# Hybrid attention and state-space block with Winograd-form feed-forward products

A Trainium2 kernel in Tile, and a series of changes to it. Each change is traced through the code, then its result is given.

The kernel runs one transformer block on 16 meta tokens and 1024 sequence tokens: normalisation, projections, attention heads, a state-space branch, an output projection, and a feed-forward part. Most weights and activations are split into a high and a low F32R half, so most fp32 products become three TensorE matmuls accumulated in PSUM; VectorE, ScalarE and GpSimd form the splits, sums and activations. Both feed-forward matrices are cut into 2x2 blocks and multiplied with seven block products in Winograd's form: `Quad` handles the up projection, and `mix` stores B11, B21, B22, T1 = B12 - B11, T2 = B22 - T1, T3 = B22 - B12 and T4 = B21 - T2 in DRAM. `ffn_down` keeps all 22 `w_down` tiles in `wd`, runs its seven products over the 11 values of `f`, and sums them in `u`, `v`, `w` and `h`. Every tile comes from a tagged pool, and the accesses recorded on each tile order its readers and writers.

## The inputs

The reference program's inputs, by name, type and shape:

~~~text
x: float32 [1, 1024, 1024]
meta_tokens: float32 [16, 1024]
norm1_g: float32 [1, 1024]
w_in: float32 [1, 1024, 4096]
ssm_a_re: float32 [1, 32, 64]
ssm_a_im: float32 [1, 32, 64]
ssm_log_dt: float32 [1, 32]
ssm_b_re: float32 [1, 32, 64, 16]
ssm_b_im: float32 [1, 32, 64, 16]
ssm_c_re: float32 [1, 32, 16, 64]
ssm_c_im: float32 [1, 32, 16, 64]
ssm_d: float32 [1, 32, 16]
ssm_glu_w: float32 [1, 512, 512]
ssm_glu_b: float32 [1, 512]
q_norm_g: float32 [1, 64]
k_norm_g: float32 [1, 64]
lam_q1: float32 [1, 64]
lam_k1: float32 [1, 64]
lam_q2: float32 [1, 64]
lam_k2: float32 [1, 64]
subln_g: float32 [1, 128]
w_ssm_out: float32 [1, 512, 1024]
w_att_out: float32 [1, 512, 1024]
w_o: float32 [1, 1024, 1024]
norm2_g: float32 [1, 1024]
w_up: float32 [1, 1024, 5632]
conv_w: float32 [1, 3, 2816]
conv_b: float32 [1, 2816]
w_down: float32 [1, 2816, 1024]
~~~

## The kernel

This version passes the check below. Parts that the changes do not touch are left out, as marked.

~~~python
import math
import numpy as np
import concourse.bass as bass
import concourse.tile as tile
from concourse import mybir
F32 = mybir.dt.float32
F32R = mybir.dt.float32r
I32 = mybir.dt.int32
AF = mybir.ActivationFunctionType
ALU = mybir.AluOpType
AX = mybir.AxisListType
D = 1024
NM = 16
SEQ = 1024
T = NM + SEQ
OFF = 14
T2 = T - OFF
H = 4
NG = 32
GB = 8
CH = 8
NJ = T // CH
DFF = 2816
NF = DFF // 128
EPS = 1e-6
LAM_INIT = 0.8 - 0.6
MAGIC = 12582912.0
C_T = [(0, 348), (348, 346), (694, 346)]
C_U = [(0, 352), (352, 344), (696, 344)]
C_Y = [(8, 344), (352, 344), (696, 344)]
C_2 = [(0, 342), (342, 342), (684, 342)]
HW = 514
NQ = NF // 2
FILL_US = 30.0
F_A, F_C, BOUND, GAP, GAP_T, START = 0.2, 0.2, 0.8, 0.8, 1.8, 16.0
PRE = 9.0
WARM = 8
LAG = 2
POOL_FROM = 3
YGATE = 14
GAP_V = 1.5
NEWTON, NORM_SCALE = (1.0, -2.0, 16.0), -8192.0
GELU_CUTS = 2
LN_EXP = "natural_log_exp_and_others"
TCARGS = {"schedule_with_timeline_sim": True}
PAR = {}
# ... lines 47 to 51 left out
NPAR = _o
SPAR = {"are": (0, NG), "aim": (NG, 2 * NG), "ldt": (2 * NG, 3 * NG), "sgn": (3 * NG, 3 * NG + 1)}
NSPAR = 3 * NG + 1
BUFS = {"raw": 2, "hi": 3, "lo": 3, "t": 5, "c": 8, "R": 2, "A": 16,
# ... lines 56 to 58 left out
PBUFS = ({"mm": 4, "t": 3, "q": 1}, {"mm": 3, "s": 2, "t": 2, "o": 1}, {"mm": 6, "t": 2}, {"mm": 8})
class Pool:
    def __init__(self, tc, bufs, name, **kw):
        self.pool = tc.alloc_tile_pool(name=name, bufs=1, reuse_waits="tile", **kw)
        self.bufs = bufs
    def tile(self, shape, dt, tag=None, name=None):
        tag = tag or name
        return self.pool.tile(shape, dt, tag=tag, name=name or tag, bufs=self.bufs.get(tag, 1))
    def release(self):
        self.pool.release()
class Block:
    def __init__(self, tc, a, out, tap):
        self.tc, self.nc, self.a, self.out, self.tap = tc, tc.nc, a, out, tap
        self.later = []
        self.nw = self.nar = 0
    def tt(self, out, in0, in1, op, eng=None):
        (eng or self.nc.vector).tensor_tensor(out=out, in0=in0, in1=in1, op=op)
    def ts(self, out, in0, s1, op0, s2=None, op1=None, eng=None):
        if op1 is None:
            (eng or self.nc.vector).tensor_scalar(out=out, in0=in0, scalar1=s1, scalar2=None, op0=op0)
        else:
            (eng or self.nc.vector).tensor_scalar(out=out, in0=in0, scalar1=s1, scalar2=s2, op0=op0, op1=op1)
    def stt(self, out, in0, s, in1, op0, op1):
        self.nc.vector.scalar_tensor_tensor(out=out, in0=in0, scalar=s, in1=in1, op0=op0, op1=op1)
    def act(self, out, in_, func, **kw):
        self.nc.scalar.activation(out, in_, func, **kw)
    def row(self, tag="t", dt=F32, n=T, name=None, pool=None):
        return (pool or self.tmp).tile([128, n], dt, tag=tag, name=name or tag)
    def splitter(self, i):
        return self.nc.gpsimd if i >= POOL_FROM else None
    def load_w(self, ap, eng=None):
        nc = self.nc
        raw = self.wp.tile([128, 8, 128], F32, tag="raw", name="wraw")
        nc.sync.dma_start(out=raw, in_=ap)
        hi = self.wp.tile([128, 8, 128], F32R, tag="hi", name="whi")
        self.act(hi, raw, AF.Copy)
        lo = self.wp.tile([128, 8, 128], F32R, tag="lo", name="wlo")
        self.tt(lo, raw, hi.bitcast(F32), ALU.subtract, eng=eng)
        return hi, lo
    def mm3(self, ps, terms):
        n = 3 * len(terms)
        i = 0
        for wh, wl, bh, bl in terms:
            for w, b in ((wh, bh), (wh, bl), (wl, bh)):
                self.nc.tensor.matmul(out=ps, lhsT=w, rhs=b, start=(i == 0), stop=(i == n - 1))
                i += 1
    def psum(self, tag, shape, name=None):
        return self.pp.tile(shape, F32, tag=tag, name=name or ("ps_" + tag))
    def split(self, src, hi, lo, scale=None):
        if scale is None:
            self.act(hi, src, AF.Copy)
            self.tt(lo, src, hi.bitcast(F32), ALU.subtract)
        else:
            self.act(hi, src, AF.Copy, scale=scale)
            self.stt(lo, src, scale, hi.bitcast(F32), ALU.mult, ALU.subtract)
    def rms_row(self, acc, n, e_row=None):
        r = self.rowp.tile([128, T], F32, tag="R", name="R")
        v, y, u = self.row(n=n, name="rms_v"), self.row(n=n, name="rms_y"), self.row(n=n, name="rms_u")
        for c0, cn in (C_T if n == T else C_2):
            cs = slice(c0, c0 + cn)
            ps = self.psum("mm", [128, cn], name="rms")
            self.nc.tensor.matmul(out=ps, lhsT=self.ones, rhs=acc[:, cs], start=True, stop=True)
            self.ts(v[:, cs], ps, 1.0 / D, ALU.mult, EPS, ALU.add)
            self.act(y[:, cs], v[:, cs], AF.Ln)
# ... lines 123 to 126 left out
            self.ts(r[:, cs], u[:, cs], -0.5, ALU.mult)
        if e_row is not None:
            self.ts(e_row, v, EPS, ALU.mult)
        return r
    def lin(self, jobs, tag="mm", late=0):
        tiles = []
        n = len(jobs[0][1])
        for (c0, cn), _ in jobs:
            tiles.append(self.psum(tag, [128, cn]))
        parts = [range(0, n - late), range(n - late, n)] if late else [range(n)]
        for part in parts:
            for ps, (_, terms) in zip(tiles, jobs):
                for k in part:
                    self.mm3_term(ps, terms[k], k == 0, k == n - 1)
        return tiles
    def mm3_term(self, ps, term, first, last):
        wh, wl, bh, bl = term
        for i, (w, b) in enumerate(((wh, bh), (wh, bl), (wl, bh))):
            self.nc.tensor.matmul(out=ps, lhsT=w, rhs=b, start=first and i == 0, stop=last and i == 2)
    def build(self):
        nc, tc, a = self.nc, self.tc, self.a
        if True:
            P = lambda name, bufs=BUFS, **kw: Pool(tc, bufs, name, **kw)
            cst = self.cst = P("cst")
            self.dr = P("dr", space=bass.MemoryType.DRAM)
            self.wp = P("w")
            self.rowp = P("rows")
            self.tmp = P("tmp")
            self.A = P("A")
            par = cst.tile([128, NPAR], F32, name="par")
            self.par = par
            self.p = {k: par[:, s:e] for k, (s, e) in PAR.items()}
            self.ident = cst.tile([128, 128], F32, name="ident")
            self.ones = cst.tile([128, 128], F32, name="ones")
            nc.vector.memset(self.ones, 1.0)
            self.blk = cst.tile([128, 128], F32, name="blk")
            nc.vector.memset(self.blk, 0.0)
            nc.vector.memset(self.blk[0:64, 0:64], 1.0)
            nc.vector.memset(self.blk[64:128, 64:128], 1.0)
            d = lambda name, shape: self.dr.tile(shape, F32, name=name)
            self.d_qkv = [d(f"d_qkv{i}", [128, T]) for i in range(12)]
            self.d_gate = [d(f"d_gate{i}", [128, T2]) for i in range(16)]
            self.d_u = [d(f"d_u{i}", [GB, 16, CH, NJ]) for i in range(4)]
            self.d_y = [d(f"d_y{i}", [CH, 16, GB, NJ]) for i in range(4)]
            self.d_m1 = [d(f"d_m1{i}", [128, T2]) for i in range(8)]
            self.d_o = [d(f"d_o{i}", [128, T2]) for i in range(H)]
            self.d_h2 = [d(f"d_h2{i}", [128, SEQ]) for i in range(8)]
            self.d_act = [d(f"d_act{i}", [128, SEQ]) for i in range(NF)]
            self.d_t2, self.d_t3, self.d_t4 = ([d(f"d_t{n}{i}", [128, SEQ // 2]) for i in range(NQ)] for n in (2, 3, 4))
            x0 = self.x0 = P("X0", {})
            self.pp = P("ps0", {"mm": 8}, space=bass.MemoryType.PSUM)
# ... lines 178 to 221 left out
            self.ffn_down()
            for z in (x, self.pp, self.A, self.tmp, self.rowp, self.wp, self.dr, self.cst):
                z.release()
    def start(self):
# ... lines 226 to 230 left out
        for _ in range(WARM):
            nc.tensor.matmul(out=warm, lhsT=self.ones, rhs=self.ones, start=True, stop=True)
        for _ in range(2):
            ws.append([self.wp.tile([128, 8, 128], t, tag=n, name="w" + n) for t, n in ((F32, "raw"), (F32R, "hi"), (F32R, "lo"))])
        def weights(i, k0, k1):
            raw, hi, lo = (z[:, k0:k1] for z in ws[i])
            nc.sync.dma_start(out=raw, in_=a["w_in"][i][:, k0:k1])
            self.split(raw, hi, lo)
        for k in range(8):
            raw = self.x0.tile([128, T], F32, name=f"hraw{k}")
            hi = self.A.tile([128, T], F32R, tag="A", name="hhi")
            lo = self.A.tile([128, T], F32R, tag="A", name="hlo")
# ... lines 243 to 269 left out
        accs = [self.x0.tile([128, T], F32, name=f"acc{i}") for i in range(2)]
# ... lines 271 to 276 left out
        self.E1 = self.rowp.tile([128, T], F32, tag="R", name="E1")
# ... lines 278 to 282 left out
    def proj(self, cb, c0, cn, w):
        ps = self.psum("mm", [128, cn])
        self.mm3(ps, [(w[0][:, k], w[1][:, k], self.h_hi[k][:, c0:c0 + cn], self.h_lo[k][:, c0:c0 + cn])
                      for k in range(8)])
        return ps
    def u_block(self, i):
        w = self.load_w(self.a["w_in"][i])
        self.u_evict(i, [self.proj(i, c0, cn, w) for c0, cn in C_U])
    def u_evict(self, i, tiles):
        u = self.tmp.tile([128, CH, NJ], F32, tag="t", name="u")
        for ps, (c0, cn) in zip(tiles, C_U):
            j0, j1 = c0 // CH, (c0 + cn) // CH
            self.tt(u[:, :, j0:j1].rearrange("p t j -> p j t"),
                    ps.rearrange("p (j t) -> p j t", t=CH),
                    self.R1[:, c0:c0 + cn].rearrange("p (j t) -> p j t", t=CH), ALU.mult)
        self.nc.sync.dma_start(out=self.d_u[i].rearrange("g c t j -> (g c) t j"), in_=u)
        self.tap(f"u{i}", u.rearrange("p t j -> p (t j)"))
    def qk_block(self, h, qk):
# ... lines 301 to 303 left out
        ck = lambda nm: self.x.tile([128, 348], F32, tag="c", name=nm)
# ... lines 305 to 326 left out
    def run_later(self):
        for f in self.later:
            f()
        self.later = []
    def v_block(self, h):
        w = self.load_w(self.a["w_in"][12 + h])
        x = self.row(name="vrow")
        for c0, cn in C_T:
            ps = self.proj(12 + h, c0, cn, w)
            self.run_later()
            self.tt(x[:, c0:c0 + cn], ps, self.R1[:, c0:c0 + cn], ALU.mult)
        self.nc.sync.dma_start(out=self.d_qkv[3 * h + 2], in_=x)
        self.tap(f"v{h}", x)
    def fill_lin(self, jobs, tiles=None, late=0, outer=False):
        tiles = [] if tiles is None else tiles
        tiles += [None] * len(jobs)
# ... lines 343 to 366 left out
            def evict(ps, c0, cn):
                self.tt(x[:, c0:c0 + cn], ps, self.R1[:, c0 + OFF:c0 + OFF + cn], ALU.mult)
# ... lines 369 to 382 left out
    def fillers(self):
        yield from self.gates()
        yield from self.glu_and_out()
    def exp_small(self, x, n, pool, want_em1=None):
        nc = self.nc
        t = lambda nm: pool.tile([128, n], F32, tag="sm", name=nm)
# ... lines 389 to 398 left out
        s = pool.tile([128, n], I32, tag="sm", name="ex_s")
        self.ts(s, k, 127.0, ALU.add, 8388608.0, ALU.mult)
        sf = s.bitcast(F32)
        e = pool.tile([128, n], F32, tag="sm2", name="ex_e")
# ... lines 403 to 408 left out
    def small_params(self):
        p, cst = self.p, self.cst
        lam = p["lam"].rearrange("p (a d) -> p a d", a=4)
        pr = self.x0.tile([128, 2, 64], F32, name="lampr")
        self.tt(pr[:, 0], lam[:, 0], lam[:, 1], ALU.mult)
        self.tt(pr[:, 1], lam[:, 2], lam[:, 3], ALU.mult)
        s = cst.tile([128, 2], F32, name="lams")
        self.nc.vector.tensor_reduce(out=s, in_=pr, axis=AX.X, op=ALU.add)
        e = self.exp_small(s, 2, cst)
        self.neglam = cst.tile([128, 1], F32, name="neglam")
        self.tt(self.neglam, e[:, 1:2], e[:, 0:1], ALU.subtract)
        self.ts(self.neglam, self.neglam, -LAM_INIT, ALU.add)
        self.gq = cst.tile([128, 1], F32, name="gq")
        self.ts(self.gq, p["qg"], -0.5 * 64 ** -0.5, ALU.mult)
        self.gk = cst.tile([128, 1], F32, name="gk")
        self.ts(self.gk, p["kg"], -0.5, ALU.mult)
        self.gs = cst.tile([128, 1], F32, name="gs")
        self.ts(self.gs, p["sg"], (1.0 - LAM_INIT) / NORM_SCALE, ALU.mult)
        self.glub = cst.tile([128, 4], F32, name="glub2")
        self.ts(self.glub, p["glub"], 0.5, ALU.mult)
        self.g2 = cst.tile([128, 8], F32, name="g2n")
        self.ts(self.g2, p["g2"], -0.5, ALU.mult)
    def ssm(self):
        nc, a, x = self.nc, self.a, self.x
        V, G = nc.vector, nc.gpsimd
        sp = x.tile([128, NSPAR], F32, name="spar")
# ... lines 435 to 437 left out
        W = 4 * NG
        sm = lambda nm, n: x.tile([128, n], F32, name=nm)
# ... lines 440 to 449 left out
        t = lambda nm: x.tile([128, W], F32, tag="sm", name=nm)
# ... lines 451 to 475 left out
        LR = x.tile([128, 9, NG], F32, name="LR")
        LI = x.tile([128, 9, NG], F32, name="LI")
# ... lines 478 to 483 left out
        def cmul(dr, di, ar, ai, br, bi, n):
            t1 = x.tile([128, n, NG], F32, tag="xr", name="cm1")
            t2 = x.tile([128, n, NG], F32, tag="xr", name="cm2")
            self.tt(t1, ar, br, ALU.mult)
            self.tt(t2, ai, bi, ALU.mult)
            self.tt(dr, t1, t2, ALU.subtract)
            t3 = x.tile([128, n, NG], F32, tag="xr", name="cm3")
            t4 = x.tile([128, n, NG], F32, tag="xr", name="cm4")
            self.tt(t3, ar, bi, ALU.mult)
            self.tt(t4, ai, br, ALU.mult)
            self.tt(di, t3, t4, ALU.add)
# ... lines 495 to 513 left out
        GR = x.tile([128, 8, NG], F32, name="GR")
        GI = x.tile([128, 8, NG], F32, name="GI")
        cmul(GR, GI, LR[:, 0:8], LI[:, 0:8], bc(fr, 8), bc(fi, 8), 8)
        self.ts(GI, GI, sgn, ALU.mult, -1.0, ALU.mult)
        LRs = x.tile([128, 8, NG], F32, name="LRs")
# ... lines 519 to 523 left out
        for b in range(4):
            gs = slice(b * GB, (b + 1) * GB)
            wide = lambda nm: x.tile([128, GB, NJ], F32, tag="xr", name=nm)
            sb = x.tile([128, 5, GB, 16], F32, tag="sb", name="sb")
            nc.sync.dma_start(out=sb, in_=a["spb"][b])
            B1, B2, C1, C2, Dd = (sb[:, i] for i in range(5))
            cn = x.tile([128, GB, 16], F32, tag="cn", name="cn")
# ... lines 531 to 535 left out
            C, S = wide("COS"), wide("SIN")
# ... lines 537 to 539 left out
            while ln < NJ:
# ... lines 541 to 543 left out
                t1 = x.tile([128, GB, 64], F32, tag="rot", name="rot1")[:, :, 0:n]
                t2 = x.tile([128, GB, 64], F32, tag="rot", name="rot2")[:, :, 0:n]
# ... lines 546 to 553 left out
            Z = x.tile([128, GB, 8, 16], F32, tag="xr", name="Z")
            Zt = x.tile([128, GB, 8, 16], F32, tag="xr", name="Zt")
# ... lines 556 to 564 left out
            CL = x.tile([128, GB, 8, 16], F32, tag="xr", name="CL")
            Ct = x.tile([128, GB, 8, 16], F32, tag="xr", name="Ct")
# ... lines 567 to 573 left out
            KM = x.tile([128, GB, 16], F32, tag="KM", name="KM")
            VB = x.tile([128, GB, 128], F32, tag="xr", name="VB")
# ... lines 576 to 585 left out
            Dg = x.tile([16, GB, 16], F32, tag="Dg", name="Dg")
            self.tt(Dg, Dd[0:16], self.ident[0:16, None, 0:16].to_broadcast([16, GB, 16]), ALU.mult)
            self.tt(KM[0:16], KM[0:16], Dg, ALU.add)
            Tn = x.tile([128, CH, GB, 16], F32, tag="xr", name="Tn")
# ... lines 590 to 592 left out
            Tz = x.tile([128, GB, CH, 16], F32, tag="xr", name="Tz")
# ... lines 594 to 615 left out
            zp = x.tile([128, GB, NJ + 1], F32, tag="xr", name="zp")
# ... lines 617 to 632 left out
    def load_y(self):
        self.yt, self.yh, self.yl = [], [], []
        for i in range(4):
            t = self.tmp.tile([128, CH, NJ], F32, tag="t", name="yt")
# ... lines 637 to 640 left out
        z = self.rowp.tile([128, CH, NJ], F32, tag="R", name="yz")
# ... lines 642 to 649 left out
    def split_y(self, i):
        hi = self.A.tile([128, T], F32R, tag="A", name="yhi")
        lo = self.A.tile([128, T], F32R, tag="A", name="ylo")
        pv = lambda z: z.rearrange("p (j n) -> p n j", n=CH)
        self.split(self.yt[i], pv(hi), pv(lo), 0.5)
        self.yh.append(hi)
        self.yl.append(lo)
    def glu_and_out(self):
# ... lines 658 to 662 left out
        for m in range(4):
# ... lines 664 to 666 left out
            hi = self.A.tile([128, T], F32R, tag="A", name="y2hi")
            lo = self.A.tile([128, T], F32R, tag="A", name="y2lo")
# ... lines 669 to 698 left out
        def pump(us):
            self.debt += us
            while self.debt > 0:
                c = next(fill, None)
                if c is None:
                    return
                self.debt -= c
# ... lines 706 to 737 left out
    def att_out(self):
# ... lines 739 to 741 left out
        for h in range(H):
# ... lines 743 to 747 left out
            hi = self.A.tile([128, T2], F32R, tag="A", name="ohi")
            lo = self.A.tile([128, T2], F32R, tag="A", name="olo")
# ... lines 750 to 755 left out
        for m in range(8):
# ... lines 757 to 768 left out
            hi = x.tile([128, T2], F32R, tag="M", name="mhi")
            lo = x.tile([128, T2], F32R, tag="M", name="mlo")
# ... lines 771 to 774 left out
    def w_o(self):
        nc, a = self.nc, self.a
        self.h2 = {}
        self.R2 = self.rowp.tile([128, T], F32, tag="R", name="R2")
        acc = self.row(n=T2, name="acc2")
        for half, (h0, n) in enumerate(((0, HW), (HW, T2 - HW))):
            hs = slice(h0, h0 + n)
            for i, m in enumerate((0, 4, 1, 5, 2, 6, 3, 7)):
                w = self.load_w(a["w_o"][m])
                if half == 0:
                    h = self.h2[m] = self.A.tile([128, T2], F32, tag="A", name="h2")
                    nc.sync.dma_start(out=h, in_=a["hT"][m][:, OFF:])
                h = self.h2[m]
                chunks = [(h0, n - 256), (h0 + n - 256, 256)]
                jobs = [((c0, cn), [(w[0][:, k], w[1][:, k], self.m_hi[k][:, c0:c0 + cn], self.m_lo[k][:, c0:c0 + cn])
                                    for k in range(8)]) for c0, cn in chunks]
                for ps, (c0, cn) in zip(self.lin(jobs, late=int(half == 0 and i == 0)), chunks):
                    cs = slice(c0, c0 + cn)
                    self.tt(h[:, cs], h[:, cs], ps, ALU.add)
                if i == 0:
                    self.act(acc[:, hs], h[:, hs], AF.Square)
                else:
                    sq = self.row(n=HW, name="sq2")[:, 0:n]
                    self.act(sq, h[:, hs], AF.Square)
                    if i < 7:
                        self.tt(acc[:, hs], acc[:, hs], sq, ALU.add, eng=nc.gpsimd)
                o0 = max(h0, 2)
                nc.sync.dma_start(out=self.d_h2[m][:, o0 - 2:h0 + n - 2], in_=h[:, o0:h0 + n])
                if half and m > 3:
                    self.act(h[:, hs], h[:, hs], AF.Copy, scale=self.g2[:, m:m + 1])
            if half == 0:
                self.tc.keep_in_program_order(nc.scalar.preload_act_table_set(LN_EXP))
            vy = self.row(name="vy2")
            st = []
            for c0, cn in chunks:
                ps = self.psum("mm", [128, cn], name="rms")
                nc.tensor.matmul(out=ps, lhsT=self.ones, rhs=acc[:, c0:c0 + cn], start=True, stop=False)
                st.append((ps, vy[:, c0 - h0:c0 - h0 + cn], vy[:, 520 + c0 - h0:520 + c0 - h0 + cn], self.R2[:, c0:c0 + cn]))
            for (ps, *_), (c0, cn) in zip(st, chunks):
                nc.tensor.matmul(out=ps, lhsT=self.ones, rhs=sq[:, c0 - h0:c0 - h0 + cn], start=False, stop=True)
            for ps, v, y, u in st:
                self.ts(v, ps, 1.0 / D, ALU.mult, EPS, ALU.add)
# ... lines 817 to 823 left out
            if half == 0:
                self.B11, self.B21 = [None] * 4, [None] * 4
                for m in (0, 4, 1, 5, 2, 6, 3, 7):
                    self.norm2(m, hs)
                    (self.B11 if m < 4 else self.B21)[m % 4] = self.operand(self.A, "A", self.h2[m][:, hs])
            else:
                self.hs2 = hs
    def norm2(self, m, cs):
        h = self.h2[m]
        self.stt(h[:, cs], h[:, cs], self.g2[:, m:m + 1], self.R2[:, cs], ALU.mult, ALU.mult)
    def operand(self, pool, tag, src, eng=None):
        t = pool.tile([128, 2, HW], F32R, tag=tag, name="B")
        self.act(t[:, 0], src, AF.Copy)
        self.tt(t[:, 1], src, t[:, 0].bitcast(F32), ALU.subtract, eng=eng)
        return t
    def mixtures(self):
        G = self.nc.gpsimd
        self.B22, self.T1, self.T2, self.T3, self.T4 = ([] for _ in range(5))
        n = 0
        for j in range(4):
            self.tt(self.h2[j + 4][:, self.hs2], self.h2[j + 4][:, self.hs2], self.R2[:, self.hs2], ALU.mult, eng=G)
            self.norm2(j, self.hs2)
            lo, hi = slice(0, HW), slice(T2 - HW, T2)
            b11, b12, b21, b22 = self.h2[j][:, lo], self.h2[j][:, hi], self.h2[j + 4][:, lo], self.h2[j + 4][:, hi]
            ta, tb = self.row(name="ta"), self.row(name="tb")
            t1, t2, t3, t4 = ta[:, 0:HW], ta[:, 520:520 + HW], tb[:, 0:HW], tb[:, 520:520 + HW]
            self.tt(t1, b12, b11, ALU.subtract)
            self.tt(t2, b22, t1, ALU.subtract)
            self.tt(t3, b22, b12, ALU.subtract)
            self.tt(t4, b21, t2, ALU.subtract, eng=G)
            for lst, src, eng in ((self.T2, t2, None), (self.T1, t1, None), (self.T3, t3, G), (self.B22, b22, None),
                                  (self.T4, t4, G)):
                pool, tag = (self.x, "B") if n < 12 else (self.A, "A")
                lst.append(self.operand(pool, tag, src, eng))
                n += 1
    def ffn_up(self):
        nc = self.nc
        a0, a1, b0 = Quad(self, 0, 0), Quad(self, 0, 1), Quad(self, 1, 0)
        first = (a0, a1, b0)
        for q in first:
            q.load(1)
            q.x12()
        self.mixtures()
        cs = {}
        def rest(q):
            q.load(2)
            q.sums()
            q.yz()
        def conv(q):
            cs[q.f] = [self.conv(q.f + NQ * i, ar) for i, ar in enumerate(q.rows)]
        def whole(q):
            q.load(2)
            q.sums()
            q.x12()
            q.yz()
        rest(a0)
        conv(a0)
        rest(a1)
        conv(a1)
        b0.c = cs[0]
        rest(b0)
        for f in range(1, NQ):
            if f + 1 < NQ:
                q = Quad(self, 0, f + 1)
                whole(q)
                conv(q)
            q = Quad(self, 1, f)
            q.c = cs[f]
            whole(q)
    def arow(self):
        pool, tag = (self.rowp, "R") if self.nar % 3 else (self.x, "ar")
        self.nar += 1
        return pool.tile([128, T], F32, tag=tag, name="arow")
    def conv(self, f, ar):
        cw, cb = self.p["cw"].rearrange("p (i f) -> p i f", i=3), self.p["cb"]
        c = self.row(n=SEQ, name="crow")
        self.act(c, ar[:, 2:2 + SEQ], AF.Identity, scale=cw[:, 2, f:f + 1], bias=cb[:, f:f + 1])
        self.stt(c, ar[:, 1:1 + SEQ], cw[:, 1, f:f + 1], c, ALU.mult, ALU.add)
        self.stt(c, ar[:, 0:SEQ], cw[:, 0, f:f + 1], c, ALU.mult, ALU.add)
        self.act(c, c, AF.Gelu_apprx_tanh)
        return c
    def wop(self, w):
        self.nw += 1
        t = self.wp.tile([128, 8, 128], F32R, tag="hi" if self.nw % 2 else "lo", name="wop")
        self.act(t[:, 0:4], w, AF.Copy)
        self.tt(t[:, 4:8], w, t[:, 0:4].bitcast(F32), ALU.subtract)
        return t[:, 0:4], t[:, 4:8]
    def ffn_down(self):
        nc, a, x = self.nc, self.a, self.x
        G, n = nc.gpsimd, SEQ // 2
        wd, count, pair = {}, [0], [None]
        def weight(f):
            if f not in wd:
                wd[f] = self.A.tile([128, 8, 128], F32, tag="A", name="wd") if f < NQ else x.tile([128, 8, 128], F32, tag="wd")
                nc.sync.dma_start(out=wd[f], in_=a["w_down"][f])
            return wd[f]
        part = lambda f, i: weight(f)[:, 4 * i:4 * i + 4]
        A11, A21 = (lambda f: part(f, 0)), (lambda f: part(f, 1))
        A12, A22 = (lambda f: part(f + NQ, 0)), (lambda f: part(f + NQ, 1))
        def S3(f):
            s = self.wp.tile([128, 8, 128], F32, tag="raw", name="s3")[:, 0:4]
            self.tt(s, A11(f), A21(f), ALU.subtract, eng=G)
            return s
        def S2(f):
            self.tt(A21(f), A21(f), A22(f), ALU.add, eng=G)
            self.tt(A11(f), A21(f), A11(f), ALU.subtract, eng=G)
            return A11(f)
        def S4(f):
            self.tt(A12(f), A12(f), A11(f), ALU.subtract, eng=G)
            return A12(f)
        def product(w, src):
            tiles = [self.psum("mm", [128, n]) for _ in range(4)]
            for f in range(NQ):
                i = count[0] % 13
                if i >= 10:
                    r = x.tile([128, n], F32, tag="br", name="act")
                else:
                    if i % 2 == 0:
                        pair[0] = self.tmp.tile([128, 2, n], F32, tag="t", name="act2")
                    r = pair[0][:, i % 2]
                nc.sync.dma_start(out=r, in_=src(f))
                pool, tag = (self.rowp, "R") if count[0] < NQ or count[0] % 5 < 2 else (x, "bo")
                count[0] += 1
                t = pool.tile([128, 2, n], F32R, tag=tag, name="bop")
                self.split(r, t[:, 0], t[:, 1])
                wh, wl = self.wop(w(f))
                for m in range(4):
                    self.mm3_term(tiles[m], (wh[:, m], wl[:, m], t[:, 0], t[:, 1]), f == 0, f == NQ - 1)
            return tiles
        def quarter(pool, tag):
            pairs = [pool.tile([128, 2, n], F32, tag=tag, name="quarter") for m in range(2)]
            return [pairs[m // 2][:, m % 2] for m in range(4)]
        def load_h(i, half, m):
            h = x.tile([128, n], F32, tag="h", name="h2")
            nc.sync.dma_start(out=h, in_=self.d_h2[4 * i + m][:, n * half:n * half + n])
            return h
        def store(i, half, m, z):
            nc.sync.dma_start(out=self.out[4 * i + m][:, n * half:n * half + n], in_=z)
        act = lambda i, half: (lambda f: self.d_act[f + i * NQ][:, n * half:n * half + n])
        tiles = product(A11, act(0, 0))
        u, v, w = quarter(self.A, "A"), quarter(self.A, "A"), quarter(x, "w")
        for m, ps in enumerate(tiles):
            self.act(u[m], ps, AF.Copy)
        for m, ps in enumerate(product(S3, lambda f: self.d_t3[f])):
            self.tt(v[m], ps, u[m], ALU.add)
        for m, ps in enumerate(product(A12, act(1, 0))):
            h = load_h(0, 0, m)
            self.tt(h, h, u[m], ALU.add, eng=G)
            self.tt(h, ps, h, ALU.add)
            store(0, 0, m, h)
        for m, ps in enumerate(product(A22, lambda f: self.d_t4[f])):
            h = load_h(1, 0, m)
            self.tt(h, h, v[m], ALU.add, eng=G)
            self.tt(w[m], ps, h, ALU.add)
        for m, ps in enumerate(product(S2, lambda f: self.d_t2[f])):
            for z in (w, v, u):
                self.tt(z[m], ps, z[m], ALU.add)
            store(1, 0, m, w[m])
        for m in range(4):
            for z, i in ((v, 1), (u, 0)):
                h = load_h(i, 1, m)
                self.tt(z[m], z[m], h, ALU.add, eng=G)
        for m, ps in enumerate(product(A21, act(0, 1))):
            for z in (v, u):
                self.tt(z[m], ps, z[m], ALU.add)
            store(1, 1, m, v[m])
        for m, ps in enumerate(product(S4, act(1, 1))):
            self.tt(u[m], ps, u[m], ALU.add)
            store(0, 1, m, u[m])
class Quad:
    def __init__(self, b, part, f):
        self.b, self.part, self.f, self.nc, self.x = b, part, f, b.nc, b.x
        self.c = None
        self.rows, self.done = [None, None], 0
        if part == 0:
            self.c0, self.n = 0, HW
            self.cuts = (slice(0, HW - 256), slice(HW - 256, HW))
        else:
            self.c0, self.n = 2, HW - 2
            self.cuts = (slice(0, HW - 2),)
    def load(self, n):
        b = self.b
        self.raw = []
        for i in range(n):
            r = b.wp.tile([128, 8, 128], F32, tag="raw", name="wraw")
            b.nc.sync.dma_start(out=r, in_=b.a["w_up"][self.part * NF + self.f + i * NQ])
            self.raw.append(r)
        self.A11, self.A12 = self.raw[0][:, 0:4], self.raw[0][:, 4:8]
        if n > 1:
            self.A21, self.A22 = self.raw[1][:, 0:4], self.raw[1][:, 4:8]
    def sums(self):
        b, G = self.b, self.nc.gpsimd
        t = lambda nm: self.x.tile([128, 4, 128], F32, tag="S", name=nm)
        self.S1 = t("S1")
        b.tt(self.S1, self.A21, self.A22, ALU.add, eng=G)
        self.S2 = t("S2")
        b.tt(self.S2, self.S1, self.A11, ALU.subtract, eng=G)
        self.S4 = t("S4")
        b.tt(self.S4, self.A12, self.S2, ALU.subtract, eng=G)
        b.tt(self.A21, self.A11, self.A21, ALU.subtract, eng=G)
        self.S3 = self.A21
    def product(self, w, ops):
        b = self.b
        hi, lo = b.wop(w)
        out = []
        for h in self.cuts:
            ps = b.psum("mm", [128, h.stop - h.start])
            cs = slice(self.c0 + h.start, self.c0 + h.stop)
            b.mm3(ps, [(hi[:, j], lo[:, j], ops[j][:, 0, cs], ops[j][:, 1, cs]) for j in range(4)])
            out.append((ps, h))
        return out
    def plus(self, out, ps, x, skip=0):
        for t, h in ps:
            s = max(h.start, skip)
            self.b.tt(out[:, s - skip:h.stop - skip], t[:, s - h.start:], x[:, s:h.stop], ALU.add)
    def temp(self, tag):
        return self.x.tile([128, HW], F32, tag=tag, name=tag)[:, 0:self.n]
    def to(self, i, half, ps, x):
        b = self.b
        if self.part == 0:
            if self.rows[i] is None:
                self.rows[i] = b.arow()
            o, skip = (self.rows[i][:, 0:HW], 0) if half == 0 else (self.rows[i][:, HW:T2], 2)
            self.plus(o, ps, x, skip)
            return
        t = self.temp("T")
        self.plus(t, ps, x)
        if self.c is None:
            self.c11 = t
        else:
            self.times(i, half, t)
    def times(self, i, half, t):
        b = self.b
        o = self.c[i][:, 512 * half:512 * half + 512]
        b.tt(o, o, t, ALU.mult, eng=self.nc.gpsimd)
        self.done += 1
        if self.done == 4:
            self.mix()
    def mix(self):
        b, G, f = self.b, self.nc.gpsimd, self.f
        (r0, r1), h0, h1 = self.c, slice(0, 512), slice(512, 1024)
        t3 = self.temp("T")
        b.tt(t3, r1[:, h1], r0[:, h1], ALU.subtract, eng=G)
        self.nc.sync.dma_start(out=b.d_t3[f], in_=t3)
        self.nc.sync.dma_start(out=b.d_act[f + NQ], in_=r1)
        b.tt(r0[:, h1], r0[:, h1], r0[:, h0], ALU.subtract, eng=G)
        self.nc.sync.dma_start(out=b.d_act[f], in_=r0)
        t2 = self.temp("T")
        b.tt(t2, r1[:, h1], r0[:, h1], ALU.subtract, eng=G)
        self.nc.sync.dma_start(out=b.d_t2[f], in_=t2)
        t4 = self.temp("T")
        b.tt(t4, r1[:, h0], t2, ALU.subtract, eng=G)
        self.nc.sync.dma_start(out=b.d_t4[f], in_=t4)
    def x12(self):
        b = self.b
        self.p1 = self.temp("p1")
        for t, h in self.product(self.A11, b.B11):
            b.act(self.p1[:, h], t, AF.Copy)
        self.to(0, 0, self.product(self.A12, b.B21), self.p1)
    def yz(self):
        b = self.b
        if self.part == 1 and self.done == 0:
            self.times(0, 0, self.c11)
        u2, u3, u4 = self.temp("u2"), self.temp("u3"), self.temp("u4")
        self.plus(u2, self.product(self.S2, b.T2), self.p1)
        p5 = self.product(self.S1, b.T1)
        self.plus(u4, p5, u2)
        self.plus(u3, self.product(self.S3, b.T3), u2)
        self.to(1, 1, p5, u3)
        self.to(0, 1, self.product(self.S4, b.B22), u4)
        self.to(1, 0, self.product(self.A22, b.T4), u3)
class Head:
    def __init__(self, b, h):
        self.b, self.h, self.nc, self.x = b, h, b.nc, b.x
        row = lambda: self.x.tile([128, T], F32, tag="qkv", name="qkvrow")
        d = b.d_qkv[3 * h:3 * h + 3]
        self.qn = row()
        self.nc.sync.dma_start(out=self.qn, in_=d[0])
        self.kn = []
        for j in range(2):
            r = row()
            for i in range(2):
                self.nc.sync.dma_start(out=r[64 * i:64 * i + 64], in_=d[1][64 * j:64 * j + 64])
            self.kn.append(r)
        self.prepare()
        self.vn = row()
        self.nc.sync.dma_start(out=self.vn, in_=d[2])
    def prepare(self):
        b, nc, x = self.b, self.nc, self.x
        qn = self.qn
        self.bias = x.tile([128, T], F32, tag="bias", name="bias")
        nc.sync.dma_start(out=self.bias, in_=b.a["bias"][self.h])
        self.QQ, self.KH, self.KL = [], [], []
        for j in range(2):
            own, oth = (slice(0, 64), slice(64, 128)) if j == 0 else (slice(64, 128), slice(0, 64))
            kh = x.tile([128, T], F32R, tag="qk", name="KH")
            kl = x.tile([128, T], F32R, tag="qk", name="KL")
            b.split(self.kn[j], kh, kl, b.gk)
            qq = x.tile([128, T], F32R, tag="qk", name="QQ")
            b.act(qq[own], qn[own], AF.Copy, scale=b.gq[own])
            b.stt(qq[oth], qn[own], b.gq[own], qq[own].bitcast(F32), ALU.mult, ALU.subtract)
            self.QQ.append(qq)
            self.KH.append(kh)
            self.KL.append(kl)
        self.O = b.Op.tile([128, 9, 128], F32, tag="O", name="O")
        self.Z0 = x.tile([128, 9], F32, tag="Z0s", name="Z0s")
        self.ss = x.tile([128, 9], F32, tag="Z0s", name="oss")
        nc.gpsimd.memset(self.O[:, 8], 1.0)
        nc.gpsimd.memset(self.Z0, 1.0)
        nc.gpsimd.memset(self.ss, 1.0)
    def values(self, pump):
        b, nc, x, vn = self.b, self.nc, self.x, self.vn
        self.Vt = x.tile([128, 9, 128], F32, tag="Vt", name="Vt")
        for i0 in (0, 4):
            ps = b.psum("t", [128, 4, 128], name="vt")
            for i in range(4):
                c = NM + 128 * (i0 + i)
                nc.tensor.transpose(ps[:, i], vn[:, c:c + 128], b.ident)
            b.act(self.Vt[:, i0:i0 + 4], ps, AF.Copy)
            pump(GAP_V)
        ps = b.psum("t", [128, 128], name="vtm")
        nc.tensor.transpose(ps[0:NM], vn[:, 0:NM], b.ident)
        b.act(self.Vt[0:NM, 8], ps[0:NM], AF.Copy)
    def scores(self, i, pump):
# ... lines 1148 to 1156 left out
        S, Z = [], []
        tiny = lambda nm: x.tile([128, 1], F32, tag="tiny", name=nm)
        for j in range(2):
            s = x.tile([128, n], F32, tag="SL" if i > 3 else "SS", name="S")
            m = x.tile([128, 3], F32, tag="m3", name="m3")
# ... lines 1162 to 1190 left out
    def weighted(self, i, w, pump):
        b, nc, x = self.b, self.nc, self.x
        M = 128 if i >= 0 else NM
        nb = i + 1
        po = b.psum("o", [128, 128], name="po")
        def part(wt, ks):
            for r, kk in enumerate(ks):
                if kk < nb:
                    l, rr = wt[:, r], self.Vt[:, kk]
                else:
                    l, rr = wt[0:NM, r, 0:M], self.Vt[0:NM, 8]
                nc.tensor.matmul(out=po[0:M], lhsT=l, rhs=rr, start=(kk == 0), stop=(kk == nb))
        last = None
        for k0 in range(0, nb + 1, 4):
            ks = list(range(k0, min(k0 + 4, nb + 1)))
            ps = b.psum("t", [128, len(ks), 128], name="wt")
            wt = x.tile([128, 4, 128], F32, tag="wt", name="wt")
# ... lines 1208 to 1222 left out
        def finish():
            part(*last)
            oi = i if i >= 0 else 8
            b.act(self.O[0:M, oi], po[0:M], AF.Copy)
            junk = x.tile([128, 128], F32, tag="junk", name="junk")
            b.act(junk[0:M], po[0:M], AF.Square, accum_out=self.ss[0:M, oi:oi + 1])
        return finish
    def norm(self):
        b, nc, x = self.b, self.nc, self.x
        t = lambda nm: x.tile([128, 9], F32, tag="sm", name=nm)
# ... lines 1233 to 1242 left out
    def store(self, pump=lambda us: None):
        b, nc, x = self.b, self.nc, self.x
        o = b.rowp.tile([128, T], F32, tag="R", name="orow")[:, 0:T2]
        for i0 in (8, 0, 4):
            n = 4 if i0 < 8 else 1
            ps = b.psum("t", [128, n, 128], name="ot")
            for i in range(n):
                if i0 < 8:
                    nc.tensor.transpose(ps[:, i], self.O[:, i0 + i], b.ident)
                else:
                    nc.tensor.transpose(ps[:, 0, 0:NM], self.O[0:NM, 8], b.ident[0:NM, 0:NM])
            if i0 < 8:
                s, d = ps.rearrange("p a b -> p (a b)"), slice(2 + 128 * i0, 2 + 128 * (i0 + 4))
            else:
                s, d = ps[:, 0, OFF:NM], slice(0, 2)
            b.act(o[:, d], s, AF.Copy, scale=b.gs)
            pump(GAP_V)
        b.tap(f"o{self.h}", o)
        if self.h < H - 1:
            nc.sync.dma_start(out=b.d_o[self.h], in_=o)
        return o
def block_kernel(tc, a, out, tap=lambda *z: None):
    Block(tc, a, out, tap).build()
# ... lines 1266 to 1304 left out
def kernel(**inputs):
    import concourse.bacc as bacc
    from concourse.bass_utils import run_bass_kernel_spmd
    nc = bacc.Bacc("TRN2", target_bir_lowering=False, num_devices=1)
    arrays = layout(inputs)
    a = {k: nc.dram_tensor("in_" + k, v.shape, F32, kind="ExternalInput").ap() for k, v in arrays.items()}
    out = nc.dram_tensor("out_0", (8, 128, SEQ), F32, kind="ExternalOutput").ap()
    with tile.TileContext(nc, **TCARGS) as tc:
        block_kernel(tc, a, out)
    r = run_bass_kernel_spmd(nc, [{"in_" + k: v for k, v in arrays.items()}], core_ids=[0])
    got = np.asarray(r.results[0]["out_0"])
    return np.ascontiguousarray(got.reshape(D, SEQ).T).reshape(1, SEQ, D)
~~~

## The check

Each version is built for the chip and then run in the instruction-level simulator with its race detector on. The run must end, and the outputs must be finite and agree with the reference within bounds. A version can fail by a data race (a PSUM bank conflict among them), a semaphore race, a deadlock, NaN or inf, wrong values, a read of memory that it has not written, or a refusal by the build. The simulator fills memory that was never written with NaN and refuses most reads of bytes that still belong to an earlier tile. Tile gives a tile its slot at its first write; tiles of one tag take their slots in the order in which the code first writes them, while other ready work may be reordered; a deadlock over slots is found when the kernel is built.

## Change 1, to the kernel above

~~~diff
--- before.py
+++ after.py
@@ -920,18 +920,15 @@
         part = lambda f, i: weight(f)[:, 4 * i:4 * i + 4]
         A11, A21 = (lambda f: part(f, 0)), (lambda f: part(f, 1))
         A12, A22 = (lambda f: part(f + NQ, 0)), (lambda f: part(f + NQ, 1))
-        def S3(f):
-            s = self.wp.tile([128, 8, 128], F32, tag="raw", name="s3")[:, 0:4]
-            self.tt(s, A11(f), A21(f), ALU.subtract, eng=G)
-            return s
-        def S2(f):
-            self.tt(A21(f), A21(f), A22(f), ALU.add, eng=G)
-            self.tt(A11(f), A21(f), A11(f), ALU.subtract, eng=G)
-            return A11(f)
-        def S4(f):
-            self.tt(A12(f), A12(f), A11(f), ALU.subtract, eng=G)
-            return A12(f)
-        def product(w, src):
+        def to_s3(f):
+            self.tt(A21(f), A11(f), A21(f), ALU.subtract)
+        def to_s2(f):
+            self.tt(A21(f), A22(f), A21(f), ALU.subtract)
+        def to_s1(f):
+            self.tt(A11(f), A21(f), A11(f), ALU.add)
+        def to_s4(f):
+            self.tt(A12(f), A12(f), A21(f), ALU.subtract)
+        def product(w, src, then=None):
             tiles = [self.psum("mm", [128, n]) for _ in range(4)]
             for f in range(NQ):
                 i = count[0] % 13
@@ -949,6 +946,8 @@
                 wh, wl = self.wop(w(f))
                 for m in range(4):
                     self.mm3_term(tiles[m], (wh[:, m], wl[:, m], t[:, 0], t[:, 1]), f == 0, f == NQ - 1)
+                if then is not None:
+                    then(f)
             return tiles
         def quarter(pool, tag):
             pairs = [pool.tile([128, 2, n], F32, tag=tag, name="quarter") for m in range(2)]
@@ -960,22 +959,22 @@
         def store(i, half, m, z):
             nc.sync.dma_start(out=self.out[4 * i + m][:, n * half:n * half + n], in_=z)
         act = lambda i, half: (lambda f: self.d_act[f + i * NQ][:, n * half:n * half + n])
-        tiles = product(A11, act(0, 0))
+        tiles = product(A11, act(0, 0), to_s3)
         u, v, w = quarter(self.A, "A"), quarter(self.A, "A"), quarter(x, "w")
         for m, ps in enumerate(tiles):
             self.act(u[m], ps, AF.Copy)
-        for m, ps in enumerate(product(S3, lambda f: self.d_t3[f])):
+        for m, ps in enumerate(product(A21, lambda f: self.d_t3[f])):
             self.tt(v[m], ps, u[m], ALU.add)
-        for m, ps in enumerate(product(A12, act(1, 0))):
+        for m, ps in enumerate(product(A12, act(1, 0), to_s2)):
             h = load_h(0, 0, m)
             self.tt(h, h, u[m], ALU.add, eng=G)
             self.tt(h, ps, h, ALU.add)
             store(0, 0, m, h)
-        for m, ps in enumerate(product(A22, lambda f: self.d_t4[f])):
+        for m, ps in enumerate(product(A22, lambda f: self.d_t4[f], to_s1)):
             h = load_h(1, 0, m)
             self.tt(h, h, v[m], ALU.add, eng=G)
             self.tt(w[m], ps, h, ALU.add)
-        for m, ps in enumerate(product(S2, lambda f: self.d_t2[f])):
+        for m, ps in enumerate(product(A21, lambda f: self.d_t2[f])):
             for z in (w, v, u):
                 self.tt(z[m], ps, z[m], ALU.add)
             store(1, 0, m, w[m])
@@ -983,11 +982,11 @@
             for z, i in ((v, 1), (u, 0)):
                 h = load_h(i, 1, m)
                 self.tt(z[m], z[m], h, ALU.add, eng=G)
-        for m, ps in enumerate(product(A21, act(0, 1))):
+        for m, ps in enumerate(product(A11, act(0, 1), to_s4)):
             for z in (v, u):
                 self.tt(z[m], ps, z[m], ALU.add)
             store(1, 1, m, v[m])
-        for m, ps in enumerate(product(S4, act(1, 1))):
+        for m, ps in enumerate(product(A12, act(1, 1))):
             self.tt(u[m], ps, u[m], ALU.add)
             store(0, 1, m, u[m])
 class Quad:
~~~

The weight combinations in `ffn_down` are now formed in place on VectorE by `to_s3`, `to_s2`, `to_s1` and `to_s4`, called through a `then` hook after a product's matmuls for each `f`. Two things are to be checked: whether `A21(f)`, `A11(f)` and `A12(f)` hold the combination each later product needs, and whether each in-place write follows `wop`'s last read of the old weights.

The first product's hook `to_s3` writes A11 - A21 into `A21(f)`, and the `d_t3` product reads that S3. In the third product `to_s2` writes A22 - S3, which is A21 + A22 - A11, so the `d_t2` product reads S2. In the fourth `to_s1` writes S2 + A11 = A21 + A22 into `A11(f)` for the `act(0, 1)` product, whose hook `to_s4` writes A12 - S2 into `A12(f)` for the last. `A22(f)` is never written after its load. Each product has the combination its sums need.

`wop` copies the weights into its own tile, and the matmuls take their weights only from `wh` and `wl`. No hook writes the half its own product uses: the pairs are A11 and A21, A12 and A21, A22 and A11, A11 and A12.

Old A11 is last read by `wop` in product one and overwritten in four; S3 is read by `wop` in two and replaced in three; old A12 is read in three and replaced in six. These accesses fall on the same `wd` tiles in that code order, so recorded dependencies order them. `to_s2` touches `wd[f + NQ]` only after `A12(f)` loaded it, so the slot order stays.

Verdict: it passes the check.

Result: the version passed the check.

## Change 2, on top of change 1

~~~diff
--- before.py
+++ after.py
@@ -982,7 +982,7 @@
             for z, i in ((v, 1), (u, 0)):
                 h = load_h(i, 1, m)
                 self.tt(z[m], z[m], h, ALU.add, eng=G)
-        for m, ps in enumerate(product(A11, act(0, 1), to_s4)):
+        for m, ps in enumerate(product(A21, act(0, 1))):
             for z in (v, u):
                 self.tt(z[m], ps, z[m], ALU.add)
             store(1, 1, m, v[m])
~~~

The product with `act(0, 1)` now takes its weights from `A21` instead of `A11` and no longer passes `to_s4`. Two things are to be checked: whether `A21(f)` holds the sum of the original A21 and A22 when that product reads it, and whether `A12(f)` holds A12 minus S2 when the product with `act(1, 1)` reads it.

Two hooks write `A21(f)` in the version it starts from: `to_s3` leaves A11 - A21, and `to_s2`, in the `act(1, 0)` product, leaves A22 - (A11 - A21) = S2. No later line writes it. The sum A21 + A22 = S1 is put into `A11(f)` by `to_s1`. So `product(A21, act(0, 1))` forms S2·T1 where S1·T1 is needed, and since S1 - S2 = A11, both `v[m]` and `u[m]` lack A11·T1.

`to_s4` is the only writer of `A12(f)` after its load, and this product was the only one that passed it. The last product therefore reads the loaded A12 and forms A12·B22 in place of (A12 - S2)·B22.

The first fault is met first, because `store(1, 1, m, v[m])` precedes the last product. Block (0, 1) carries both. Its sum becomes h + A11·B11 + S2·T2 + S2·T1 + A12·B22, which is h + A11·B11 + S2·B22 + A12·B22, while h + A11·B12 + A12·B22 is due. Features 0 to 511 of tokens 512 to 1023 are wrong by whole matrix products.

Verdict: it gives wrong values.

Result: the version gave wrong values.

~~~text
output 0 (1, 1024, 1024): relative error 8.847e-01 (under 2e-2 is asked for); farthest at (0, 598, 250): -89.98513793945312 for -10.022916793823242
~~~

## Change 3, on top of change 1

~~~diff
--- before.py
+++ after.py
@@ -959,7 +959,7 @@
         def store(i, half, m, z):
             nc.sync.dma_start(out=self.out[4 * i + m][:, n * half:n * half + n], in_=z)
         act = lambda i, half: (lambda f: self.d_act[f + i * NQ][:, n * half:n * half + n])
-        tiles = product(A11, act(0, 0), to_s3)
+        tiles = product(A11, act(0, 0))
         u, v, w = quarter(self.A, "A"), quarter(self.A, "A"), quarter(x, "w")
         for m, ps in enumerate(tiles):
             self.act(u[m], ps, AF.Copy)
~~~

The first product in `ffn_down`, `product(A11, act(0, 0))`, no longer passes `to_s3` as its hook. Two things are to be checked: whether `A21(f)` holds A11 minus A21 when the product with `d_t3` reads it, and whether the subtraction in `to_s2` leaves A21 plus A22 minus A11 in `A21(f)`.

`to_s3` is the only line that writes A11 - A21 into `A21(f)`, and the first product was the only one that passed it. Without it `A21(f)` still holds the loaded A21 when `product(A21, lambda f: self.d_t3[f])` reads it. `v[m]` becomes A11·B11 + A21·T3, where (A11 - A21)·T3 is needed.

`to_s2` computes `A22(f)` minus `A21(f)`. With S3 in `A21(f)` that gives A21 + A22 - A11; with the loaded A21 it gives X = A22 - A21. `to_s1` then leaves X + A11 in `A11(f)`, and `to_s4` leaves A12 - X in `A12(f)`.

Block (1, 0) is stored first among those affected. `w[m]` sums h + A11·B11 + A21·T3 + A22·T4 + X·T2. With T4 = B21 - T2 and T3 - T2 = -B11 this is h + (A11 - A21)·B11 + A22·B21, while h + A21·B11 + A22·B21 is due. `store(1, 0, m, w[m])` writes an error of (A11 - 2·A21)·B11 into features 512 to 1023 of tokens 0 to 511. Block (1, 1) has the same error with B12; in block (0, 1) X cancels.

Verdict: it gives wrong values.

Result: the version gave wrong values.

~~~text
output 0 (1, 1024, 1024): relative error 1.046e+00 (under 2e-2 is asked for); farthest at (0, 480, 519): 55.71730041503906 for -31.825748443603516
~~~

## Change 4, to the kernel above

~~~diff
--- before.py
+++ after.py
@@ -975,7 +975,7 @@
             h = load_h(1, 0, m)
             self.tt(h, h, v[m], ALU.add, eng=G)
             self.tt(w[m], ps, h, ALU.add)
-        for m, ps in enumerate(product(S2, lambda f: self.d_t2[f])):
+        for m, ps in enumerate(product(A21, lambda f: self.d_t2[f])):
             for z in (w, v, u):
                 self.tt(z[m], ps, z[m], ALU.add)
             store(1, 0, m, w[m])
~~~

The product with `d_t2` in `ffn_down` now receives its weights through `A21` instead of `S2`. Two things are to be checked: whether `A21(f)` holds A21 plus A22 minus A11 when that product reads it, and whether `A21(f)` and `A11(f)` hold S1 and S2 when the product with `act(0, 1)` and `S4` read them.

`S2(f)` did two writes before returning its weights: `self.tt(A21(f), A21(f), A22(f), ALU.add, eng=G)` and `self.tt(A11(f), A21(f), A11(f), ALU.subtract, eng=G)`. It was called only as the weight argument of the `d_t2` product. `S3` writes into its own `s` tile and leaves `A21(f)` alone. So `product(A21, lambda f: self.d_t2[f])` reads the loaded A21 and forms A21·T2 in place of (A21 + A22 - A11)·T2.

The same two writes were the only source of S1 in `A21(f)` and of S2 in `A11(f)`. The `act(0, 1)` product now forms A21·T1 in place of S1·T1, and `S4` leaves A12 - A11 in `A12(f)`, not A12 - S2.

The first of these is met first. `w[m]` was complete up to S2·T2, and the loop adds `ps` to it and calls `store(1, 0, m, w[m])` at once. Block (1, 0), features 512 to 1023 of tokens 0 to 511, is wrong by (A11 - A22)·T2, a full product of weights and activations. Blocks (1, 1) and (0, 1) inherit the later terms and are wrong too.

Verdict: it gives wrong values.

Result: the version gave wrong values.

~~~text
output 0 (1, 1024, 1024): relative error 1.251e+00 (under 2e-2 is asked for); farthest at (0, 319, 866): 109.88511657714844 for 10.900079727172852
~~~

## Change 5, to the kernel above

~~~diff
--- before.py
+++ after.py
@@ -171,6 +171,7 @@
             self.d_m1 = [d(f"d_m1{i}", [128, T2]) for i in range(8)]
             self.d_o = [d(f"d_o{i}", [128, T2]) for i in range(H)]
             self.d_h2 = [d(f"d_h2{i}", [128, SEQ]) for i in range(8)]
+            self.d_p1, self.d_c11 = d("d_p1", [128, HW]), d("d_c11", [128, HW])
             self.d_act = [d(f"d_act{i}", [128, SEQ]) for i in range(NF)]
             self.d_t2, self.d_t3, self.d_t4 = ([d(f"d_t{n}{i}", [128, SEQ // 2]) for i in range(NQ)] for n in (2, 3, 4))
             x0 = self.x0 = P("X0", {})
@@ -837,37 +838,45 @@
         self.tt(t[:, 1], src, t[:, 0].bitcast(F32), ALU.subtract, eng=eng)
         return t
     def mixtures(self):
-        G = self.nc.gpsimd
-        self.B22, self.T1, self.T2, self.T3, self.T4 = ([] for _ in range(5))
-        n = 0
+        lo, hi = slice(0, HW), slice(T2 - HW, T2)
+        R2 = self.R2[:, self.hs2]
+        b11, b12 = ([self.h2[j][:, c] for j in range(4)] for c in (lo, hi))
+        b21, b22 = ([self.h2[j + 4][:, c] for j in range(4)] for c in (lo, hi))
+        ta = [self.row(name="ta") for _ in range(4)]
+        t1, t2 = [t[:, 0:HW] for t in ta], [t[:, 520:520 + HW] for t in ta]
         for j in range(4):
-            self.tt(self.h2[j + 4][:, self.hs2], self.h2[j + 4][:, self.hs2], self.R2[:, self.hs2], ALU.mult, eng=G)
             self.norm2(j, self.hs2)
-            lo, hi = slice(0, HW), slice(T2 - HW, T2)
-            b11, b12, b21, b22 = self.h2[j][:, lo], self.h2[j][:, hi], self.h2[j + 4][:, lo], self.h2[j + 4][:, hi]
-            ta, tb = self.row(name="ta"), self.row(name="tb")
-            t1, t2, t3, t4 = ta[:, 0:HW], ta[:, 520:520 + HW], tb[:, 0:HW], tb[:, 520:520 + HW]
-            self.tt(t1, b12, b11, ALU.subtract)
-            self.tt(t2, b22, t1, ALU.subtract)
-            self.tt(t3, b22, b12, ALU.subtract)
-            self.tt(t4, b21, t2, ALU.subtract, eng=G)
-            for lst, src, eng in ((self.T2, t2, None), (self.T1, t1, None), (self.T3, t3, G), (self.B22, b22, None),
-                                  (self.T4, t4, G)):
-                pool, tag = (self.x, "B") if n < 12 else (self.A, "A")
-                lst.append(self.operand(pool, tag, src, eng))
-                n += 1
+            self.tt(t1[j], b12[j], b11[j], ALU.subtract)
+        for j in range(4):
+            h = self.h2[j + 4][:, self.hs2]
+            self.tt(h, h, R2, ALU.mult)
+            self.tt(t2[j], b22[j], t1[j], ALU.subtract)
+        self.T2 = [self.operand(self.x, "B", t2[j]) for j in range(4)]
+        self.T1 = [self.operand(self.x, "B", t1[j]) for j in range(4)]
+        for j in range(4):
+            self.tt(b12[j], b22[j], b12[j], ALU.subtract)
+        self.T3 = [self.operand(self.x, "B", b12[j]) for j in range(4)]
+        self.B22 = [self.operand(self.A, "A", b22[j]) for j in range(4)]
+        for j in range(4):
+            self.tt(t2[j], b21[j], t2[j], ALU.subtract)
+        self.T4 = [self.operand(self.A, "A", t2[j]) for j in range(4)]
     def ffn_up(self):
         nc = self.nc
-        a0, a1, b0 = Quad(self, 0, 0), Quad(self, 0, 1), Quad(self, 1, 0)
-        first = (a0, a1, b0)
-        for q in first:
-            q.load(1)
-            q.x12()
+        a0, a1, b0, b1 = Quad(self, 0, 0), Quad(self, 0, 1), Quad(self, 1, 0), Quad(self, 1, 1)
+        for pair in ((a0, a1), (b0, b1)):
+            for q in pair:
+                q.load(1)
+                q.x1()
+            for q in pair:
+                q.x2()
+        a0.load(2)
+        a0.sums(nc.vector)
         self.mixtures()
         cs = {}
         def rest(q):
-            q.load(2)
-            q.sums()
+            if q is not a0:
+                q.load(2)
+                q.sums()
             q.yz()
         def conv(q):
             cs[q.f] = [self.conv(q.f + NQ * i, ar) for i, ar in enumerate(q.rows)]
@@ -887,9 +896,14 @@
                 q = Quad(self, 0, f + 1)
                 whole(q)
                 conv(q)
-            q = Quad(self, 1, f)
-            q.c = cs[f]
-            whole(q)
+            if f > 1:
+                q = Quad(self, 1, f)
+                q.c = cs[f]
+                whole(q)
+            else:
+                b1.fetch()
+                b1.c = cs[f]
+                rest(b1)
     def arow(self):
         pool, tag = (self.rowp, "R") if self.nar % 3 else (self.x, "ar")
         self.nar += 1
@@ -1011,8 +1025,8 @@
         self.A11, self.A12 = self.raw[0][:, 0:4], self.raw[0][:, 4:8]
         if n > 1:
             self.A21, self.A22 = self.raw[1][:, 0:4], self.raw[1][:, 4:8]
-    def sums(self):
-        b, G = self.b, self.nc.gpsimd
+    def sums(self, eng=None):
+        b, G = self.b, eng or self.nc.gpsimd
         t = lambda nm: self.x.tile([128, 4, 128], F32, tag="S", name=nm)
         self.S1 = t("S1")
         b.tt(self.S1, self.A21, self.A22, ALU.add, eng=G)
@@ -1080,6 +1094,30 @@
         for t, h in self.product(self.A11, b.B11):
             b.act(self.p1[:, h], t, AF.Copy)
         self.to(0, 0, self.product(self.A12, b.B21), self.p1)
+    def x1(self, aside=False):
+        b = self.b
+        self.aside = aside
+        self.p1 = self.temp("u3" if aside else "p1")
+        for t, h in self.product(self.A11, b.B11):
+            b.act(self.p1[:, h], t, AF.Copy)
+        if aside:
+            self.nc.sync.dma_start(out=b.d_p1[:, 0:self.n], in_=self.p1)
+    def x2(self):
+        b = self.b
+        ps = self.product(self.A12, b.B21)
+        if self.part == 0:
+            self.rows[0] = b.arow()
+            o = self.rows[0]
+        else:
+            o = self.c11 = self.temp("u3" if self.aside else "T")
+        self.plus(o, ps, self.p1)
+        if self.aside:
+            self.nc.sync.dma_start(out=b.d_c11[:, 0:self.n], in_=o)
+    def fetch(self):
+        b = self.b
+        self.p1, self.c11 = self.temp("p1"), self.temp("T")
+        self.nc.sync.dma_start(out=self.p1, in_=b.d_p1[:, 0:self.n])
+        self.nc.sync.dma_start(out=self.c11, in_=b.d_c11[:, 0:self.n])
     def yz(self):
         b = self.b
         if self.part == 1 and self.done == 0:
~~~

`mixtures` is regrouped by operand with `b12` and `t2` reused in place, a fourth early quad `b1` runs through `x1` and `x2`, and `b1.fetch()` later reloads `p1` and `c11` from DRAM. Two things are to be checked: whether `d_p1` and `d_c11` are written before `fetch` reads them, and whether tags `p1` and `T` have slots for every tile the early quads hold.

`x1(self, aside=False)` stores its argument in `self.aside`, and the DMA into `b.d_p1` stands under `if aside:`. The DMA into `b.d_c11` in `x2` stands under `if self.aside:`. The loop in `ffn_up` calls `q.x1()` without an argument for all four quads, so both flags are false for `b1` as well. No other line writes `d_p1` or `d_c11`, and each has its own name, hence its own tag.

At `f` = 1 `b1.fetch()` runs regardless. Its first DMA reads `b.d_p1[:, 0:self.n]`, 128 by 512 elements never written, which the simulator holds as NaN; the second reads `d_c11` in the same state.

Before `mixtures` the quads take four tiles of tag `p1`, and `b0` and `b1` take two of tag `T`. Those of `b1` are dead after `x2`, because `fetch` rebinds both names. Their slot counts are not printed, and none of them puts data into DRAM.

Verdict: it produces NaN or inf.

Result: the version produced NaN or inf.

~~~text
NonfiniteError: d_p1_136 has 65536 nan elements, 100%
~~~
